# A change to a kernel

A Trainium2 kernel in raw Bass. Each change is traced through the code before it is run; then its result is given, and at the end why.

## The inputs

From the reference program:

~~~python
D_MODEL = 1024
BATCH = 1
SEQ = 512
DEPTH = 1
DEC_BATCH = 8
DEC_SEQ = 4
PAST_LEN = 4096
PAGE_SIZE = 128
W_POOL = D_MODEL // 2
POOL_WINDOWS = (2, 4, 8, 16)
N_POOL_GROUPS = len(POOL_WINDOWS)
POOL_GC = W_POOL // N_POOL_GROUPS
POOL_HIST = max(POOL_WINDOWS) - 1
W_SGU = D_MODEL // 2
SGU_HEADS = 4
SGU_HC = W_SGU // SGU_HEADS
CHUNK = 128
W_CONV = D_MODEL // 2
CONV_WIDTH = 31
CONV_HIST = CONV_WIDTH - 1
N_BRANCH = 3
IN_COLS = W_POOL + 2 * W_SGU + 2 * W_CONV + N_BRANCH * D_MODEL
N_GROUPS = 4
EXPERTS_PER_GROUP = 8
N_EXPERTS = N_GROUPS * EXPERTS_PER_GROUP
TOP_K_INNER = 2
D_EXPERT = D_MODEL // 2
MOE_BLOCK = 128
EPS = 1e-6
kernel_name = 'hybrid_pool_sgu_conv_hmoe_step'
_drawn_inputs = setup_inputs
def setup_inputs(seed: int = 0) -> dict:
    key = jax.random.key(seed)
    ks = jax.random.split(key, 32)
    f32 = jnp.float32
    def nrm(k, shape, scale):
        return jax.random.normal(k, shape, f32) * scale
    L = DEPTH
    return {
        'x_prompt': nrm(ks[0], (BATCH, SEQ, D_MODEL), 1.0),
        'x_sample': nrm(ks[1], (DEC_BATCH, DEC_SEQ, D_MODEL), 1.0),
        'state_pool': nrm(ks[2], (L, DEC_BATCH, POOL_HIST, W_POOL), 1.0),
        'state_conv': nrm(ks[3], (L, DEC_BATCH, CONV_HIST, W_CONV), 0.5),
        'mix_norm_g': 1.0 + nrm(ks[4], (L, D_MODEL), 0.05),
        'w_in': nrm(ks[5], (L, D_MODEL, IN_COLS), D_MODEL ** -0.5),
        'pool_w': nrm(ks[6], (L, N_POOL_GROUPS, POOL_GC, POOL_GC), POOL_GC ** -0.5),
        'pool_scale': 1.0 + nrm(ks[7], (L, W_POOL), 0.1),
        'sgu_norm_g': 1.0 + nrm(ks[8], (L, W_SGU), 0.05),
        'sgu_norm_b': nrm(ks[9], (L, W_SGU), 0.02),
        'sgu_w': nrm(ks[10], (L, SGU_HEADS, CHUNK, CHUNK), CHUNK ** -0.5),
        'sgu_b': 1.0 + nrm(ks[11], (L, SGU_HEADS, CHUNK), 0.1),
        'conv_w': nrm(ks[12], (L, CONV_WIDTH, W_CONV), CONV_WIDTH ** -0.5),
        'conv_b': nrm(ks[13], (L, W_CONV), 0.02),
        'conv_norm_g': 1.0 + nrm(ks[14], (L, W_CONV), 0.05),
        'conv_norm_b': nrm(ks[15], (L, W_CONV), 0.02),
        'w_branch_pool': nrm(ks[16], (L, W_POOL, D_MODEL), W_POOL ** -0.5),
        'w_branch_sgu': nrm(ks[17], (L, W_SGU, D_MODEL), W_SGU ** -0.5),
        'w_branch_conv': nrm(ks[18], (L, W_CONV, D_MODEL), W_CONV ** -0.5),
        'w_out': nrm(ks[19], (L, D_MODEL, D_MODEL), D_MODEL ** -0.5),
        'ffn_norm_g': 1.0 + nrm(ks[20], (L, D_MODEL), 0.05),
        'w_group': nrm(ks[21], (L, D_MODEL, N_GROUPS), D_MODEL ** -0.5),
        'b_group': nrm(ks[22], (L, N_GROUPS), 0.01),
        'w_router': nrm(ks[23], (L, D_MODEL, N_EXPERTS), D_MODEL ** -0.5),
        'b_router': nrm(ks[24], (L, N_EXPERTS), 0.01),
        'w_gate_e': nrm(ks[25], (L, N_EXPERTS, D_MODEL, D_EXPERT), D_MODEL ** -0.5),
        'w_up_e': nrm(ks[26], (L, N_EXPERTS, D_MODEL, D_EXPERT), D_MODEL ** -0.5),
        'w_down_e': nrm(ks[27], (L, N_EXPERTS, D_EXPERT, D_MODEL), D_EXPERT ** -0.5),
        'final_norm_g': 1.0 + nrm(ks[28], (D_MODEL,), 0.05),
    }
def setup_inputs(seed=0):
    import zlib
    import numpy as np
    out = dict(_drawn_inputs(seed))
    spreads = {}
    factors = {'b_router': 4.28}
    for name, (base, spread) in spreads.items():
        noise = np.random.default_rng([zlib.crc32(name.encode()), seed]).standard_normal(out[name].shape)
        drawn = base * np.exp(spread * noise) if base else spread * noise
        out[name] = __import__('jax').numpy.asarray(drawn.astype(out[name].dtype))
    for name, factor in factors.items():
        out[name] = (out[name] * factor).astype(out[name].dtype)
    return out
~~~

## The kernel

This version passes the check below. Parts that the changes do not touch are left out, as marked.

~~~python
from contextlib import ExitStack
import concourse.bass as bass
import concourse.mybir as mybir
import numpy as np
from concourse.alu_op_type import AluOpType as ALU
F32 = mybir.dt.float32
F32R = mybir.dt.float32r
I32 = mybir.dt.int32
ACT = mybir.ActivationFunctionType
AX = mybir.AxisListType.X
P = 128
D = 1024
KD = D // P
W = 512
KW = W // P
SEQ = 512
NSEQ, STEP = 8, 4
NS = NSEQ * STEP
T = SEQ + NS
HT = T // 2
NCH = SEQ // P + 1
PH, CH = 15, 30
TAPS = 31
WINDOWS = (2, 4, 8, 16)
NG, EPG, NE = 4, 8, 32
DE = 512
CAP = 64
MAXB = T // CAP
NOVF = (2 * T - 1) // CAP
NBLK = NE + NOVF
EPS = 1e-6
OFF = 8192.0
PEXT = PH + SEQ + NSEQ * (PH + STEP)
CEXT = CH + SEQ + NSEQ * (CH + STEP)
IN_COLS = W * 5 + 3 * D
def chunk_rows(c):
    return P if c < NCH - 1 else NS
def _columns(parts):
    at, out = 0, {}
    for name, n in parts:
        out[name] = slice(at, at + n)
        at += n
    return out, at
CONST, NCONST = _columns([
# ... lines 45 to 73 left out
def build(nc, d, out):
    ctx = ExitStack()
    with ctx:
        program(nc, d, out, ctx)
def program(nc, d, out, ctx):
    def sb(name, shape, dt=F32):
        return ctx.enter_context(nc.sbuf_tensor(name, shape, dt))
    def next_place():
        return (nc.sbuf_base + 31) // 32 * 32
    def over(name, shape, dt, tensor_at, first=0):
        return nc.alloc_sbuf_tensor_at(name, shape, dt, offset=tensor_at + 4 * first)
    def sem(name):
        return ctx.enter_context(nc.semaphore(name))
# ... lines 87 to 101 left out
    row_a = sb("row_a", [P, T])
    router = sb("router", [P, KD, NG + NE])
    router_b = sb("router_b", [P, NG + NE])
    stat = sb("stat", [P, 112])
# ... lines 106 to 109 left out
    ps = ctx.enter_context(nc.psum_tensor("ps", [P, 8, 512], F32))
# ... lines 111 to 124 left out
    SPARE = (3 * KW * T + 4736) // 2
# ... lines 126 to 137 left out
    xT = xx[:, 0:KD * T].rearrange("p (k t) -> p k t", t=T)
# ... lines 139 to 151 left out
    at = [0]
    def scratch(*shape):
        n = int(np.prod(shape))
        v = mid[:, at[0]:at[0] + n]
        at[0] += n
        assert at[0] <= 4736
        if len(shape) == 2:
            v = v.rearrange("p (a b) -> p a b", b=shape[1])
        return v
# ... lines 161 to 168 left out
    ident = const["ident"]
    MG, PSC, CB, CG, CNB, TAP, FG = 0, 8, 12, 16, 20, 24, 24 + 4 * TAPS
    xn2_dram = nc.dram_tensor("xn2_rows", (T, D), F32, kind="Internal").ap()
    y_dram = nc.dram_tensor("expert_rows", (T * 2 * 2, W), F32, kind="Internal").ap()
    def slot(r):
        return ps[:, 2 * r:2 * r + 2, 0:HT]
    def slot_flat(r, n=T):
        return ps[:, 2 * r:2 * r + 2, :].rearrange("p b n -> p (b n)")[:, 0:n]
    def halves(v):
        return v.rearrange("p (b n) -> p b n", b=2)
    def y_place(c):
        if c < 4:
            return gu0[:].rearrange("p m k f -> p (m k f)")[:, c * 2 * D:(c + 1) * 2 * D]
        return slot1[:, 0:2 * D]
    def halves_at(t, q):
        return t[:, bass.ds(q, 1)].rearrange("p a (b n) -> p (a b) n", b=2)
    logits = scratch(NCH, NG + NE)
# ... lines 186 to 207 left out
    both = scratch(5, 2 * NCH)
# ... lines 209 to 221 left out
    product = sem("product")
    act_took = sem("act_took")
    dve_took = sem("dve_took")
# ... lines 225 to 288 left out
    N_SETUP = KD + 4
    A_SETUP, D_SETUP = KD + 3, KD + 1
    N_PROJ, A_PROJ = N_SETUP + 16, A_SETUP + 16
    N_V, A_V = N_PROJ + NCH, A_PROJ + NCH
    N_G0, A_G0 = N_V + 4, A_V + 4
    N_S, A_S, D_S = N_G0 + 11, A_G0 + 2 + KW, D_SETUP + 5 + KW
    NJ = D // (2 * P)
    N_D1, A_D1, D_D1 = N_S + 8 * (NJ - 1), A_S + 4 * (NJ - 1), D_S + 4 * (NJ - 1)
    N_D2, D_D2 = N_D1 + 6, D_D1 + 6
    N_B, A_B, D_B = N_D2 + 16, A_D1 + 8, D_D2 + 8
    N_O, D_O = N_B + 2 * NCH, D_B + 2 * NCH
    N_T, A_T, D_T = N_O + KD, A_B + KD // 2, D_O + KD // 2
    N_L = N_T + 2
    w_in = d["w_in"][0]
    proj_cols = [3 * W, 3 * W + 256, 4 * W, 4 * W + 256, 0, 256, W, W + 256, 2 * W, 2 * W + 256]
    def gate_pair(b, j):
        return w_in[:, 5 * W + b * D + j * 256:][:, 0:256]
    def branch_pair(b, j):
        return d[("w_branch_pool", "w_branch_sgu", "w_branch_conv")[b]][0][:, j * 256:(j + 1) * 256]
    pairs = [w_in[:, c:c + 256] for c in proj_cols] + [gate_pair(b, 0) for b in range(2)]
    for j in range(NJ):
        pairs += [branch_pair(b, j) for b in range(2)]
        if j + 1 < NJ:
            pairs += [gate_pair(b, j + 1) for b in range(2)]
    for i in range(NJ // 2):
        pairs += [gate_pair(2, 2 * i + c) for c in range(2)] + [branch_pair(2, 2 * i + c) for c in range(2)]
    pairs += [d["w_out"][0][:, j * 256:(j + 1) * 256] for j in range(4)]
    FIRST_G0, FIRST_D1, FIRST_D2 = 10, 12, 12 + 4 * NJ - 2
    FIRST_OUT = len(pairs) - 4
    LATE_TAPS = 3
    EARLY_TAPS = TAPS - LATE_TAPS * (NJ - 1)
    FINAL_ORDER = (0, 1, 2, 3, 4)
    def expert_gu(m, e):
        w = d["w_gate_e" if m == 0 else "w_up_e"][0]
        return w[bass.ds(e, 1)].rearrange("e (h p c) f -> p (e h) (c f)", h=2, c=4)
    def expert_dn(e):
        return d["w_down_e"][0][bass.ds(e, 1)].rearrange("e (h p c) n -> p (e h) (c n)", h=2, c=2)
    @block.sync
    def _(sp):
        for c in range(NCH):
            src = d["x_prompt"][0][c * P:(c + 1) * P] if c < NCH - 1 else d["x_sample"].rearrange("b i n -> (b i) n")
            sp.dma_start(x[0:chunk_rows(c), c], src).then_inc(x_loaded[c], 16)
        sp.dma_start(cst[:], d["shape_constants"]).then_inc(const_loaded, 16)
        sp.dma_start(param_rows[0:124, 0], d["conv_w"][0].rearrange("k (q c) -> (k q) c", c=P)).then_inc(param_loaded, 16)
        for first, name in ((MG, "mix_norm_g"), (PSC, "pool_scale"), (CB, "conv_b"), (CG, "conv_norm_g"),
                            (CNB, "conv_norm_b"), (24, "ffn_norm_g")):
            rows = d[name][0].rearrange("(k c) -> k c", c=P)
            sp.dma_start(param_rows[first:first + rows.shape[0], 1], rows).then_inc(param_loaded, 16)
        for n in range(2):
            sp.dma_start(wring[n], pairs[n].rearrange("(k p) n -> p k n", p=P)).then_inc(wring_loaded[n], 16)
        for a in range(2):
            sp.dma_start(conv_rows[0:120, a], d["state_conv"][0][4 * a:4 * a + 4].rearrange("b i c -> (b i) c")).then_inc(rows_loaded, 16)
        sp.dma_start(pool_rows[0:120], d["state_pool"][0].rearrange("b i c -> (b i) c")).then_inc(rows_loaded, 16)
        sp.dma_start(sgu_w_rows, d["sgu_w"][0].rearrange("h t s -> t h s")).then_inc(rows_loaded, 16)
        sp.wait_ge(zeroed, 1)
        for b in range(NSEQ):
            for h in range(KW):
                sp.dma_start(step_w[b * STEP:(b + 1) * STEP, h, b * STEP:(b + 1) * STEP],
                             d["sgu_w"][0][h, 0:STEP, 0:STEP].rearrange("t s -> s t")).then_inc(step_loaded, 16)
        late = [
# ... lines 349 to 351 left out
            (bias_rows[:], d["sgu_b"][0].partition_broadcast(P)),
            (router[:, :, 0:NG], d["w_group"][0].rearrange("(k p) n -> p k n", p=P)),
            (router[:, :, NG:], d["w_router"][0].rearrange("(k p) n -> p k n", p=P)),
            (router_b[:, 0:NG], d["b_group"][0].partition_broadcast(P)),
            (router_b[:, NG:], d["b_router"][0].partition_broadcast(P)),
        ]
        for dst, src in late:
# ... lines 359 to 361 left out
        for n in range(2, len(pairs)):
            if n == FIRST_D1 + 2:
# ... lines 364 to 368 left out
                for b in range(NSEQ):
                    r = slice(b * STEP, (b + 1) * STEP)
                    sp.dma_start(out["pool_sample"][0][b, PH - STEP:PH], states[r, 1]).then_inc(states_stored, 16)
                    sp.dma_start(out["conv_sample"][0][b, CH - STEP:CH], states[r, 3]).then_inc(states_stored, 16)
# ... lines 373 to 377 left out
            sp.wait_ge(low_ready, n - 1)
            rows = pairs[n].rearrange("(k p) n -> p k n", p=P)
            sp.dma_start(wring[n % 2][:, 0:rows.shape[1]], rows).then_inc(wring_loaded[n % 2], 16)
        def load_gate_up(e, s, m):
            rows = gu[s][:, m].rearrange("p (h c) f -> p h (c f)", h=2)
            sp.dma_start(rows, expert_gu(m, e)).then_inc(gu_loaded[s], 16)
        def load_down(e, s):
            sp.dma_start(dn[s].rearrange("p (h c) n -> p h (c n)", h=2), expert_dn(e)).then_inc(dn_loaded[s], 16)
# ... lines 386 to 403 left out
        def load_expert(e, s, after):
            sp.wait_ge(gu_done, after)
            for m in range(2):
                load_gate_up(e, s, m)
            sp.wait_ge(dn_done, after)
            load_down(e, s)
# ... lines 410 to 427 left out
        for c in (4, 0, 1, 2, 3):
            n = chunk_rows(c)
            sp.dma_start(y_place(c)[0:n], y_rows[c * P:c * P + n]).then_inc(y_loaded[c], 16)
        for i, c in enumerate(FINAL_ORDER):
            sp.wait_ge(final_done, i + 1)
            n = chunk_rows(c)
            dst = out["y_prompt"][0][c * P:(c + 1) * P] if c < NCH - 1 else out["y_sample"].rearrange("b i n -> (b i) n")
            sp.dma_start(dst, x[0:n, c]).then_inc(outs_stored, 16)
        sp.wait_ge(outs_stored, 16 * (1 + NCH))
        sp.wait_ge(states_stored, 16 * (4 + 2 * NSEQ))
    @block.tensor
    def _(pe):
        pe.wait_ge(const_loaded, 16)
        pe.wait_ge(param_loaded, 16 * 7)
        pe.transpose(ps[:, 6, 0:124], param_rows[0:124, 0], ident[0:124, 0:124])
        pe.transpose(ps[:, 6, 124:124 + 32], param_rows[0:32, 1], ident[0:32, 0:32]).then_inc(product, 1)
        pe.wait_ge(x_normed, NCH)
        for k in range(KD):
# ... lines 446 to 449 left out
            for c in range(NCH):
                n = chunk_rows(c)
                last = pe.transpose(ps[:, 2 * (k % 4) + c // 4, (c % 4) * P:(c % 4) * P + n],
                                    x[0:n, c, k * P:(k + 1) * P], ident[0:n, 0:n])
            last.then_inc(product, 1)
        pe.wait_ge(rows_loaded, 16 * 4)
# ... lines 456 to 468 left out
        def column_tiles(s, rhs, kt, r, c):
            high, low = rhs
            for k in range(kt):
                for w, parts in ((w_high[s], (high, low)), (w_low[s], (high,))):
                    for half in range(2):
                        for part in parts:
                            last = pe.matmul(ps[:, 2 * r + half, 0:HT], w[:, k, c * P:(c + 1) * P],
                                             part[:, k, half * HT:(half + 1) * HT],
                                             start=(k == 0 and len(parts) == 2 and part is high),
                                             stop=(k == kt - 1 and len(parts) == 1))
            return last
# ... lines 480 to 490 left out
        def token_chunks(lhs, w, s):
            for c in range(NCH):
                n = chunk_rows(c)
                for k in range(KD):
                    last = pe.matmul(ps[0:n, c, s * 256:(s + 1) * 256], lhs[:, k, c * P:c * P + n], w[:, k],
                                     start=(k == 0), stop=(k == KD - 1))
                if s == 1:
                    last.then_inc(product, 1)
            if s == 0:
                last.then_inc(half_rows, 1)
        def token_chunks(lhs, s, tiles_ready=None):
            high, low = lhs
            for c in range(NCH):
                n = chunk_rows(c)
                for k in range(KD):
                    if c == 0 and k >= KD - 2 and tiles_ready is not None:
                        pe.wait_ge(tiles_ready, k + 1)
                    for part, w in ((high, w_high[s]), (high, w_low[s]), (low, w_high[s])):
                        last = pe.matmul(ps[0:n, c, s * 256:(s + 1) * 256], part[:, k, c * P:c * P + n], w[:, k],
                                         start=(k == 0 and part is high and w is w_high[s]),
                                         stop=(k == KD - 1 and part is low))
                if s == 1:
                    last.then_inc(product, 1)
            if s == 0:
                last.then_inc(half_rows, 1)
# ... lines 516 to 519 left out
        for g in range(4):
# ... lines 521 to 524 left out
            column_tiles(g // 2, xs, KD, (g + 3) % 4, g % 2).then_inc(product, 1)
        for n, (rows, prompt, sample) in enumerate([
            (PH, lambda q: proj[:, 8 + q, SEQ - PH:SEQ], lambda q: proj[:, 8 + q, SEQ:T]),
            (CH, lambda q: cext[:, q, SEQ:SEQ + CH], lambda q: proj[:, q, SEQ:T]),
        ]):
# ... lines 530 to 533 left out
            for q in range(KW):
                pe.transpose(ps[0:rows, bank, q * P:(q + 1) * P], prompt(q), ident)
                last = pe.transpose(ps[0:NS, bank + 1, q * P:(q + 1) * P], sample(q), ident)
            last.then_inc(product, 1)
        pe.wait_ge(act_took, A_G0)
# ... lines 539 to 554 left out
        for g in range(KW):
            r = (g + 2) % 4
            pe.wait_ge(dve_took, D_SETUP + g + 2)
            for half in range(2):
                last = pe.matmul(ps[:, 2 * r + half, 0:HT], pool_w[:, g], pool_d[:, g, half * HT:(half + 1) * HT],
                                 start=True, stop=True)
            last.then_inc(product, 1)
        def branches(i, first_slot):
            for b in range(4):
# ... lines 564 to 569 left out
                elif b < 3:
                    pe.wait_ge(act_took, A_D1 - 2 + b)
                else:
                    pe.wait_ge(dve_took, D_D1 + 1)
                column_tiles(b // 2, (y_high[b // 2], y_low[b // 2]), KW, (first_slot + b) % 4, b % 2).then_inc(product, 1)
        def channel_sum(r, src):
            for half in range(2):
                for q in range(KW):
                    last = pe.matmul(ps[:, 2 * r + half, 0:HT], const["ones"], src[:, q, half * HT:(half + 1) * HT],
                                     start=(q == 0), stop=(q == KW - 1))
            last.then_inc(product, 1)
# ... lines 581 to 589 left out
        pe.wait_ge(act_took, A_D1 - 3)
        channel_sum(0, yc)
        branches(NJ - 1, 1)
        pe.wait_ge(squared, KW)
        pe.wait_ge(dve_took, D_D1 + 2)
        channel_sum(1, squares)
        with pe.Fori(0, NJ // 2) as i:
            for g in range(4):
                if g % 2 == 0:
                    pe.wait_ge(low_ready, i * 4 + (FIRST_D2 + g // 2 + 1))
                pe.wait_ge(dve_took, i * 4 + (D_D2 - 3 + g))
                column_tiles(g // 2, xs, KD, (g + 2) % 4, g % 2).then_inc(product, 1)
            pe.wait_ge(conv_low, KW)
            for b in range(4):
                if b % 2 == 0:
                    pe.wait_ge(low_ready, i * 4 + (FIRST_D2 + 2 + b // 2 + 1))
                pe.wait_ge(act_took, i * 4 + (A_D1 + b + 1))
                column_tiles(b // 2, (y_high[2], y_low[2]), KW, (b + 2) % 4, b % 2).then_inc(product, 1)
        pe.wait_ge(merged_low, KD - 2)
        with pe.Fori(0, 2) as i:
            for s in range(2):
                pe.wait_ge(low_ready, i * 2 + (FIRST_OUT + s + 1))
                if s == 0:
                    pe.wait_ge(dve_took, i * NCH + D_B)
                token_chunks((m_high, m_low), s, merged_low)
        def logit_part(k):
            pe.wait_ge(*((act_took, A_B + k // 2 + 1) if k % 2 == 0 else (dve_took, D_O + k // 2 + 1)))
            for half in range(2):
                last = pe.matmul(ps[0:NG + NE, 6 + half, 0:HT], router[:, k], xT[:, k, half * HT:(half + 1) * HT],
                                 start=(k == 0), stop=(k == KD - 1))
            return last
        for k in range(KD):
            pe.wait_ge(dve_took, D_B + NCH + min(2 * k + 2, NCH) if k < 3 else D_O)
            if k >= 3:
                pe.wait_ge(*((act_took, A_B + (k - 3) // 2 + 1) if k % 2 == 1 else (dve_took, D_O + (k - 3 + 1) // 2)))
            for c in range(NCH):
                n = chunk_rows(c)
                last = pe.transpose(ps[:, 2 * (k % 3) + c // 4, (c % 4) * P:(c % 4) * P + n],
                                    x[0:n, c, k * P:(k + 1) * P], ident[0:n, 0:n])
            last.then_inc(product, 1)
            if k >= 1:
                logit_part(k - 1)
        logit_part(KD - 1).then_inc(product, 1)
        pe.wait_ge(dve_took, D_T + 1)
        for c in range(NCH):
            n = chunk_rows(c)
            last = pe.transpose(ps[0:n, 0, c * (NG + NE):(c + 1) * (NG + NE)], row_a[0:NG + NE, c * P:c * P + n],
                                ident[0:NG + NE, 0:NG + NE])
        last.then_inc(product, 1)
        pe.wait_ge(chosen, 1)
        pe.matmul(ps[:, 2, 0:NCH * NE], const["before"], chosen_mask.rearrange("p c e -> p (c e)"), start=True, stop=True)
        pe.matmul(ps[:, 3, 0:NCH * NE], const["ones"], chosen_mask.rearrange("p c e -> p (c e)"),
                  start=True, stop=True).then_inc(product, 1)
        pe.wait_ge(tables_in, 1)
        for c in range(2 * NCH):
            last = pe.matmul(ps[:, 4, 0:2 * NBLK], at_place[:, c], in_block[:, c], start=(c == 0), stop=(c == 2 * NCH - 1))
        last.then_inc(product, 1)
        def turn_rows(e, s, turn, free):
            pe.wait_ge(xg_loaded[s], turn * 16 + 16)
            if free is not None:
                pe.wait_ge(xgT_ready, free)
            v = xg[s].rearrange("p (m c) -> p m c", c=4)
            for c in range(4):
                last = pe.transpose(ps[:, s, c * P:(c + 1) * P], v[:, :, c], ident)
            last.then_inc(xg_turned, 1)
        def gate_up(e, s, w, loads, free):
            pe.wait_ge(xgT_ready, e + 1)
            pe.wait_ge(gu_loaded[w], loads * 32)
            if free is not None:
                pe.wait_ge(hid_ready, free)
            for k in range(KD):
                for g in range(2):
                    last = pe.matmul(ps[g * CAP:(g + 1) * CAP, 2 + s].rearrange("p (m f) -> p m f", m=2),
                                     xgT[s][:, k % 4, (k // 4) * CAP:(k // 4 + 1) * CAP],
                                     gu[w][:, :, k, g * 256:(g + 1) * 256], start=(k == 0), stop=(k == KD - 1))
            last.then_inc(gu_done, 1)
        def turn_hidden(e, s, turn, free):
            pe.wait_ge(hid_ready, e + 1)
            if free is not None:
                pe.wait_ge(hT_ready, free)
            v = hid[s].rearrange("p (m c) -> p m c", c=2)
            for c in range(2):
                last = pe.transpose(ps[:, 4 + s, c * P:(c + 1) * P], v[:, :, c], ident)
            last.then_inc(hid_turned, 1)
        def down(e, s, w, loads, free):
            pe.wait_ge(hT_ready, e + 1)
            pe.wait_ge(dn_loaded[w], loads * 16)
            if free is not None:
                pe.wait_ge(yo_ready, free)
            for k in range(4):
                for g in range(2):
                    last = pe.matmul(ps[g * CAP:(g + 1) * CAP, 6 + s], hT[s][:, k % 2, (k // 2) * CAP:(k // 2 + 1) * CAP],
                                     dn[w][:, k, g * W:(g + 1) * W], start=(k == 0), stop=(k == 3))
            last.then_inc(dn_done, 1)
        pe.wait_ge(routed, 1)
        turn_rows(0, 0, 0, None)
        turn_rows(1, 1, 0, None)
        gate_up(0, 0, 0, 1, None)
        for e in range(2):
            gate_up(e + 1, 1 - e, e + 1, 1, 1 if e else None)
            turn_hidden(e, e, 0, None)
            down(e, e, e, 1, None)
            turn_rows(e + 2, e, 1, e + 1)
        turn_hidden(2, 0, 1, 1)
        down(2, 0, 2, 1, 1)
        with pe.Fori(0, NE // 2 - 2) as i:
            for w in range(2):
                e = 2 * i + 3 + w
                gate_up(e, 1 - w, w, i + 2, e - 1)
                turn_rows(e + 1, w, i + 2, e)
                turn_hidden(e, 1 - w, i + 1 + w, e - 1)
                down(e, 1 - w, w, i + 2, e - 1)
        e = NE - 1
        gate_up(e, 1, 0, NE // 2, e - 1)
        turn_hidden(e, 1, e // 2, e - 1)
        down(e, 1, 0, NE // 2, e - 1)
        n_over = pe.value_load(ovf[0:1, NOVF:NOVF + 1], min_val=0, max_val=NOVF)
        with pe.Fori(0, NOVF) as j:
            with pe.If(n_over > j):
                turn_rows(NE + j, 0, NE // 2 + j, NE + j)
                gate_up(NE + j, 0, 0, NE // 2 + 1 + j, NE + j)
                turn_hidden(NE + j, 0, NE // 2 + j, NE + j)
                down(NE + j, 0, 0, NE // 2 + 1 + j, NE + j)
    @block.scalar
    def _(act):
        n_own = [0]
        def own(instruction):
            n_own[0] += 1
            instruction.then_inc(act_step, 1)
            act.wait_ge(act_step, n_own[0])
        def high_part(s, turn, kt=KD):
            act.wait_ge(wring_loaded[s], turn * 16 + 16)
            nc.scalar.copy(w_high[s][:, 0:kt], wring[s][:, 0:kt]).then_inc(high_ready, 1)
        act.wait_ge(zeroed, 2)
        for c in range(NCH):
            n = chunk_rows(c)
            act.wait_ge(x_loaded[c], 16)
            own(nc.scalar.activation(junk[0:n], x[0:n, c], ACT.Square, accum_out=stat[0:n, c:c + 1]))
        nc.scalar.copy(stat[:, 10:10 + NCH], stat[:, 0:NCH]).then_inc(mean_sq, 1)
        act.wait_ge(root_in, 1)
        nc.scalar.activation(stat[:, 5:5 + NCH], stat[:, 0:NCH], ACT.Sqrt).then_inc(root, 1)
        act.wait_ge(product, 1)
        nc.scalar.copy(param[:, TAP:TAP + 4 * TAPS], ps[:, 6, 0:124])
        nc.scalar.copy(param[:, FG:FG + KD], ps[:, 6, 148:156])
        nc.scalar.copy(param[:, 0:24], ps[:, 6, 124:148]).then_inc(act_took, 1)
        act.wait_ge(act_took, 1)
        for k in range(KD):
# ... lines 737 to 739 left out
        for q in range(KW):
            last = nc.scalar.copy(
                cext[:, q, CH + SEQ:].rearrange("p (b i) -> p b i", i=CH + STEP)[:, :, 0:CH],
                ps[:, 4 + q // 2, (q % 2) * 240:(q % 2) * 240 + 240].rearrange("p (b i) -> p b i", i=CH))
        last.then_inc(act_took, 1)
        act.wait_ge(product, KD + 3)
        nc.scalar.copy(pool_hist.rearrange("p q t -> p (q t)"), ps[:, 6, 0:480]).then_inc(act_took, 1)
        high_part(1, 0)
        def take_projections(lo, hi):
            with act.Fori(lo, hi) as i:
                for r in range(4):
                    act.wait_ge(product, i * 4 + (N_SETUP + r + 1))
                    nc.scalar.copy(halves_at(proj, i * 4 + r), slot(r)).then_inc(act_took, 1)
                    if r % 2 == 1:
                        high_part(r // 2, i + 1)
# ... lines 755 to 761 left out
        for c in range(NCH):
            n = chunk_rows(c)
            act.wait_ge(product, N_PROJ + c + 1)
            nc.scalar.copy(vn[0:n, c], ps[0:n, c]).then_inc(act_took, 1)
        high_part(1, 5)
        def take_gate(g, r):
            return nc.scalar.activation(halves(gates[:, g]), slot(r), ACT.Sigmoid).then_inc(act_took, 1)
        for g in range(4):
            act.wait_ge(product, N_V + g + 1)
# ... lines 771 to 773 left out
            if g == 0:
                act.wait_ge(root_in, 2)
                nc.scalar.activation(stat[:, 20:20 + NCH], stat[:, 15:15 + NCH], ACT.Sqrt).then_inc(root, 1)
        for n, rows in enumerate((PH, CH)):
            act.wait_ge(product, N_G0 + n + 1)
            bank = (6, 0)[n]
            nc.scalar.copy(states[0:rows, 2 * n], ps[0:rows, bank])
            nc.scalar.copy(states[0:NS, 2 * n + 1], ps[0:NS, bank + 1]).then_inc(act_took, 1)
        for g in range(KW):
            act.wait_ge(product, N_G0 + 7 + g + 1)
            nc.scalar.activation(halves(y_high[0][:, g]), slot((g + 2) % 4), ACT.Identity,
                                 scale=param[:, PSC + g:PSC + g + 1]).then_inc(act_took, 1)
        act.wait_ge(sgu_done, 2 * KW)
        for h in range(KW):
            nc.scalar.copy(y_high[1][:, h], yb[:, h]).then_inc(sgu_high, 1)
        with act.Fori(0, NJ - 1) as i:
            for b in range(2):
# ... lines 791 to 798 left out
        for q in range(KW):
            act.wait_ge(*((centred, q + 1) if q < KW - 1 else (dve_took, D_D1 + 1)))
            nc.scalar.activation(squares[:, q], yc[:, q], ACT.Square).then_inc(squared, 1)
        for b in range(2):
            act.wait_ge(product, N_D1 + 1 + 2 * b + 2)
            high_part(b, FIRST_D2 // 2)
        act.wait_ge(dve_took, D_D2)
        nc.scalar.activation(row_a[:], row_a[:], ACT.Sqrt).then_inc(root, 1)
        for q in range(KW):
            act.wait_ge(swish_in, q + 1)
# ... lines 809 to 812 left out
        for q in range(KW):
            act.wait_ge(yc_done, q + 1)
            nc.scalar.copy(y_high[2][:, q], yc[:, q]).then_inc(conv_high, 1)
        with act.Fori(0, NJ // 2) as i:
            for g in range(4):
# ... lines 818 to 821 left out
                    high_part(g // 2, i * 2 + (FIRST_D2 // 2 + 1), KW)
            for b in range(4):
                if b % 2 == 1:
                    act.wait_ge(product, i * 8 + (N_D2 + 4 + b + 1))
                    high_part(b // 2, i * 2 + (FIRST_D2 // 2 + 2))
                act.wait_ge(merged_done, i * 4 + b + 1)
                nc.scalar.copy(m_high[:, bass.ds(i * 4 + b, 1)].rearrange("p a t -> p (a t)"),
                               merged[:, bass.ds(i * 4 + b, 1)].rearrange("p a t -> p (a t)")).then_inc(merged_high, 1)
        act.wait_ge(half_rows, 2)
        high_part(0, FIRST_OUT // 2 + 1)
        act.wait_ge(product, N_B + NCH)
        high_part(1, FIRST_OUT // 2 + 1)
        for i in range(2):
            for c in range(NCH):
                n = chunk_rows(c)
                act.wait_ge(dve_took, D_B + i * NCH + c + 1)
                if i == 1 and c == NCH - 1:
                    act.wait_ge(product, N_O + 1)
                    nc.scalar.copy(xT[:, 0], slot_flat(0)).then_inc(act_took, 1)
                own(nc.scalar.activation(junk_h[0:n], x[0:n, c, i * W:(i + 1) * W], ACT.Square,
                                         accum_out=stat[0:n, 30 + i * NCH + c:][:, 0:1]))
        nc.scalar.copy(stat[:, 40:50], stat[:, 30:40]).then_inc(mean_sq, 1)
        for k in range(2, KD, 2):
            act.wait_ge(product, N_O + k + 1)
            nc.scalar.copy(xT[:, k], slot_flat(k % 3)).then_inc(act_took, 1)
        act.wait_ge(root_in, 3)
        nc.scalar.activation(stat[:, 55:60], stat[:, 50:55], ACT.Sqrt).then_inc(root, 1)
        act.wait_ge(rstd_in, 1)
        for c in range(NCH):
            n = chunk_rows(c)
            nc.scalar.activation(xn2[0:n, c], x[0:n, c], ACT.Identity, scale=stat[0:n, 60 + c:61 + c]).then_inc(h_scaled, 1)
        act.wait_ge(exp_in, 1)
        nc.scalar.activation(group_exp, group_exp, ACT.Exp).then_inc(exp_done, 1)
        act.wait_ge(exp_in, 2)
        nc.scalar.activation(pair_exp, pair_exp, ACT.Exp).then_inc(exp_done, 1)
        def silu(e, s, turn, free):
            act.wait_ge(gu_done, e + 1)
            if free is not None:
                act.wait_ge(hid_ready, free)
            nc.scalar.activation(sig[s], ps[:, 2 + s, 0:256], ACT.Silu).then_inc(sig_ready, 1)
        def take_hidden(e, s, turn, free):
            act.wait_ge(hid_turned, e + 1)
            if free is not None:
                act.wait_ge(dn_done, free)
            nc.scalar.copy(hT[s].rearrange("p c m -> p (c m)"), ps[:, 4 + s, 0:256]).then_inc(hT_ready, 1)
        def take_output(e, s, turn, free):
            act.wait_ge(dn_done, e + 1)
            if free is not None:
                act.wait_ge(scattered[s], turn * 16)
            nc.scalar.copy(yo[s], ps[:, 6 + s]).then_inc(yo_ready, 1)
        for e in range(2):
            for stage in (silu, take_hidden, take_output):
                stage(e, e, 0, None)
        with act.Fori(1, NE // 2) as i:
            for s in range(2):
# ... lines 877 to 884 left out
        for c in FINAL_ORDER:
            n = chunk_rows(c)
            act.wait_ge(*((summed, c + 1) if c < NCH - 1 else (pool_summed, 1)))
            own(nc.scalar.activation(flat_y[0:n, 0:D], x[0:n, c], ACT.Square, accum_out=stat[0:n, 60 + c:61 + c]))
            nc.scalar.activation(stat[0:n, 65 + c:66 + c], stat[0:n, 60 + c:61 + c], ACT.Sqrt,
                                 scale=1.0 / D, bias=stat[0:n, 95:96]).then_inc(final_root, 1)
    @block.vector
    def _(dve):
        v = nc.vector
        n_own = [0]
        def own(instruction):
            n_own[0] += 1
            instruction.then_inc(dve_step, 1)
            dve.wait_ge(dve_step, n_own[0])
        def wide(a, shape):
            return a.broadcast_to(shape)
        dve.wait_ge(mean_sq, 1)
        v.tensor_scalar(stat[:, 0:NCH], stat[:, 10:10 + NCH], 1.0 / D, EPS, ALU.mult, ALU.add).then_inc(root_in, 1)
        dve.wait_ge(root, 1)
        own(v.reciprocal(stat[:, 10:10 + NCH], stat[:, 5:5 + NCH]))
        for c in range(NCH):
            n = chunk_rows(c)
            v.tensor_scalar(x[0:n, c], x[0:n, c], stat[0:n, 10 + c:11 + c], None, ALU.mult).then_inc(x_normed, 1)
        for k in range(KD):
            dve.wait_ge(act_took, 1 + k + 1)
# ... lines 910 to 917 left out
        for k in range(KD):
            v.tensor_scalar(router[:, k], router[:, k], param[:, FG + k:FG + k + 1], None, ALU.mult)
        dve.wait_ge(zeroed, 3)
        for q in range(KW):
# ... lines 922 to 927 left out
        def tap(k, n_before):
            for q in range(KW):
                w = param[:, bass.ds(k * KW + (TAP + q), 1)]
                for part, (src, acc) in enumerate((
                    (cext[:, q, bass.ds(k, SEQ)], yc[:, q, 0:SEQ]),
                    (cext[:, q, CH + SEQ:].rearrange("p (b i) -> p b i", i=CH + STEP)[:, :, bass.ds(k, STEP)],
                     yc[:, q, SEQ:T].rearrange("p (b i) -> p b i", i=STEP)),
                )):
                    if n_before is None:
                        last = v.tensor_scalar(acc, src, w, param[:, CB + q:CB + q + 1], ALU.mult, ALU.add)
                    else:
                        dve.wait_ge(tap_step, n_before * (2 * KW) + (1 - 2 * KW + 2 * q + part))
                        last = v.scalar_tensor_tensor(acc, src, w, acc, ALU.mult, ALU.add)
                    last.then_inc(tap_step, 1)
        for k in range(EARLY_TAPS):
            tap(k, k if k else None)
        mv = stat[:, 96:106].rearrange("p (c m) -> p c m", m=2)
        bn6 = stat[:, 106:112]
        for c in range(NCH):
            n = chunk_rows(c)
            dve.wait_ge(act_took, A_PROJ + c + 1)
            own(v.bn_stats(bn6[0:n], vn[0:n, c]))
            own(v.bn_aggr(mv[0:n, c], bn6[0:n]))
        v.tensor_scalar(stat[:, 15:15 + NCH], mv[:, :, 1], EPS, None, ALU.add).then_inc(root_in, 1)
        dve.wait_ge(late_loaded, 16 * 8)
        dve.wait_ge(root, 2)
        own(v.reciprocal(stat[:, 25:25 + NCH], stat[:, 20:20 + NCH]))
        for c in range(NCH):
            n = chunk_rows(c)
            own(v.tensor_scalar(vn[0:n, c], vn[0:n, c], mv[0:n, c, 0:1], stat[0:n, 25 + c:26 + c], ALU.subtract, ALU.mult))
            own(v.tensor_tensor(vn[0:n, c], vn[0:n, c], sgu_rows[0:n, 0], ALU.mult))
            v.tensor_tensor(vn[0:n, c], vn[0:n, c], sgu_rows[0:n, 1], ALU.add).then_inc(v_normed, 1)
# ... lines 960 to 975 left out
        for g in range(KW):
            dve.wait_ge(act_took, A_S - KW + g + 1)
            v.scalar_tensor_tensor(halves(y_low[0][:, g]), slot((g + 2) % 4), param[:, PSC + g:PSC + g + 1],
                                   halves(y_high[0][:, g].bitcast(F32)), ALU.mult, ALU.subtract).then_inc(dve_took, 1)
        def merge(i, first_slot, taken):
            dve.wait_ge(act_took, i * 4 + A_S)
            for b in range(4):
                m = halves_at(merged, i * 2 + b % 2)
                t = halves(tmp[b % 2][:, 0:T])
                dve.wait_ge(product, i * 8 + (N_S + b + 1) if first_slot == 0 else N_D1 + 1 + b + 1)
                v.tensor_tensor(m if b < 2 else t, slot((first_slot + b) % 4), halves(gates[:, b]), ALU.mult).then_inc(dve_took, 1)
                if b >= 2:
                    dve.wait_ge(dve_took, i * 4 + (taken + b + 1))
                    v.tensor_tensor(m, m, t, ALU.add).then_inc(merged_part, 1)
            dve.wait_ge(merged_part, i * 2 + 2)
# ... lines 991 to 995 left out
        dve.wait_ge(tap_step, 2 * KW * TAPS)
        v.memset(stat[:, 95:96], EPS).then_inc(conv_done, 1)
        dve.wait_ge(product, N_D1 + 1)
        for q in range(KW):
            v.scalar_tensor_tensor(halves(yc[:, q]), slot(0), -1.0 / W, halves(yc[:, q]), ALU.mult, ALU.add).then_inc(
                centred if q < KW - 1 else dve_took, 1)
        merge(NJ - 1, 1, D_S + 1)
        dve.wait_ge(product, N_D2)
        v.tensor_scalar(halves(row_a[:]), slot(1), 1.0 / W, EPS, ALU.mult, ALU.add).then_inc(dve_took, 1)
        dve.wait_ge(root, 3)
        own(v.reciprocal(row_a[:], row_a[:]))
        for q in range(KW):
            own(v.tensor_tensor(yc[:, q], yc[:, q], row_a[:], ALU.mult))
            v.tensor_scalar(yc[:, q], yc[:, q], param[:, CG + q:CG + q + 1], param[:, CNB + q:CNB + q + 1],
                            ALU.mult, ALU.add).then_inc(swish_in, 1)
# ... lines 1011 to 1017 left out
        with dve.Fori(0, NJ // 2) as i:
            for b in range(4):
                m = halves_at(merged, i * 4 + b)
                t = halves(tmp[b % 2][:, 0:T])
                dve.wait_ge(act_took, i * 4 + (A_D1 + b + 1))
                dve.wait_ge(product, i * 8 + (N_D2 + 4 + b + 1))
                v.tensor_tensor(t, slot((b + 2) % 4), halves(gates[:, b]), ALU.mult).then_inc(dve_took, 1)
                dve.wait_ge(dve_took, i * 4 + (D_D2 + b + 1))
                v.tensor_tensor(m, m, t, ALU.add).then_inc(merged_done, 1)
                dve.wait_ge(merged_high, i * 4 + b + 1)
                v.tensor_tensor(halves_at(m_low, i * 4 + b), m, halves_at(m_high, i * 4 + b).bitcast(F32),
                                ALU.subtract).then_inc(merged_low, 1)
        dve.wait_ge(merged_done, KD)
        dve.wait_ge(x_again, 32)
        for i in range(2):
            for c in range(NCH):
                n = chunk_rows(c)
                dve.wait_ge(product, N_B + i * NCH + c + 1)
                v.tensor_tensor(x[0:n, c, i * W:(i + 1) * W], ps[0:n, c], x[0:n, c, i * W:(i + 1) * W],
                                ALU.add).then_inc(dve_took, 1)
        for k in range(1, KD, 2):
            dve.wait_ge(product, N_O + k + 1)
            v.tensor_copy(xT[:, k], slot_flat(k % 3)).then_inc(dve_took, 1)
            if k == 1:
                dve.wait_ge(mean_sq, 2)
                own(v.tensor_tensor(stat[:, 50:55], stat[:, 40:45], stat[:, 45:50], ALU.add))
                v.tensor_scalar(stat[:, 50:55], stat[:, 50:55], 1.0 / D, EPS, ALU.mult, ALU.add).then_inc(root_in, 1)
        dve.wait_ge(root, 4)
        v.reciprocal(stat[:, 60:65], stat[:, 55:60]).then_inc(rstd_in, 1)
        dve.wait_ge(rstd_in, 1)
        own(v.memset(logits, 0.0))
        dve.wait_ge(product, N_T + 1)
        v.tensor_copy(halves(row_a[0:NG + NE]), ps[0:NG + NE, 6:8, 0:HT]).then_inc(dve_took, 1)
        dve.wait_ge(product, N_T + 2)
        lg = ps[:, 0, 0:NCH * (NG + NE)].rearrange("p (c e) -> p c e", c=NCH)
        for c in range(NCH):
            n = chunk_rows(c)
            last = v.scalar_tensor_tensor(logits[0:n, c], lg[0:n, c], stat[0:n, 60 + c:61 + c], router_b[0:n], ALU.mult, ALU.add)
        own(last)
        def s5(i):
            return small[:, i]
        def w5(i, n):
            return wide(small[:, i].unsqueeze(2), [P, NCH, n])
        def c5(name, n):
            return wide(const[name].unsqueeze(1), [P, NCH, n])
        gl, el = logits[:, :, 0:NG], logits[:, :, NG:]
        own(v.tensor_reduce(s5(1), gl, AX, ALU.max))
        v.tensor_tensor(group_exp, gl, w5(1, NG), ALU.subtract).then_inc(exp_in, 1)
        own(v.tensor_tensor(cand[:, :, 0:NG], gl, w5(1, NG), ALU.not_equal))
        own(v.scalar_tensor_tensor(cand[:, :, 0:NG], cand[:, :, 0:NG], 64.0, c5("group", NG), ALU.mult, ALU.add))
        own(v.tensor_reduce(s5(2), cand[:, :, 0:NG], AX, ALU.min))
        own(v.tensor_tensor(cand, c5("group_of", NE), w5(2, NE), ALU.is_equal))
        own(v.tensor_tensor(masked, el, cand, ALU.mult))
        own(v.tensor_scalar(cand, cand, -1.0, 1e30, ALU.add, ALU.mult))
        own(v.tensor_tensor(masked, masked, cand, ALU.add))
        for k in range(2):
            own(v.tensor_reduce(s5(3 + k), masked, AX, ALU.max))
            own(v.tensor_tensor(cand, masked, w5(3 + k, NE), ALU.not_equal))
            own(v.scalar_tensor_tensor(cand, cand, 64.0, c5("expert", NE), ALU.mult, ALU.add))
            own(v.tensor_reduce(s5(5 + k), cand, AX, ALU.min))
            own(v.tensor_tensor(one_hot[k], c5("expert", NE), w5(5 + k, NE), ALU.is_equal))
            if k == 0:
                own(v.scalar_tensor_tensor(masked, one_hot[0], -1e31, masked, ALU.mult, ALU.add))
        v.tensor_tensor(pair_exp, s5(4), s5(3), ALU.subtract).then_inc(exp_in, 1)
        own(v.tensor_tensor(chosen_mask, one_hot[0], one_hot[1], ALU.add))
# ... lines 1083 to 1099 left out
        def b10(i, n):
            return wide(both[:, i].unsqueeze(2), [P, 2 * NCH, n])
        def c10(name, n):
            return wide(const[name].unsqueeze(1), [P, 2 * NCH, n])
# ... lines 1104 to 1110 left out
        own(v.tensor_reduce(both[:, 2], by_step, AX, ALU.add))
        own(v.scalar_tensor_tensor(both[:, 3], both[:, 2], -float(CAP), both[:, 0], ALU.mult, ALU.add))
        own(v.tensor_tensor(at_place, c10("place", P), b10(3, P), ALU.is_equal))
        own(v.tensor_tensor(both[:, 4], both[:, 1], both[:, 2], ALU.add))
# ... lines 1115 to 1126 left out
        dve.wait_ge(product, N_L + 2)
        rows = ps[:, 4, 0:2 * NBLK]
        own(v.tensor_scalar(empty, rows, 0.0, OFF, ALU.is_equal, ALU.mult))
        own(v.scalar_tensor_tensor(empty, empty, const["half"], rows, ALU.add, ALU.add))
        v.tensor_scalar(block_rows[:], empty, -2.0, None, ALU.add).then_inc(routed, 1)
        def take_rows(e, s, turn, free):
            dve.wait_ge(xg_turned, e + 1)
            if free is not None:
                dve.wait_ge(gu_done, free)
            v.tensor_copy(xgT[s].rearrange("p c m -> p (c m)"), ps[:, s]).then_inc(xgT_ready, 1)
        def times_up(e, s, turn, free):
            dve.wait_ge(sig_ready, e + 1)
            if free is not None:
                dve.wait_ge(hid_turned, free)
            v.tensor_tensor(hid[s], sig[s], ps[:, 2 + s, 256:512], ALU.mult).then_inc(hid_ready, 1)
        dve.wait_ge(xn2_stored, 16 * NCH)
        take_rows(0, 0, 0, None)
        for e in range(2):
            take_rows(e + 1, 1 - e, e, None if e == 0 else 1)
            times_up(e, e, 0, None)
        with dve.Fori(1, NE // 2 - 1) as i:
# ... lines 1148 to 1155 left out
        with dve.Fori(0, NOVF) as j:
            with dve.If(n_over > j):
                take_rows(NE + j, 0, NE // 2 + j, NE + j)
                times_up(NE + j, 0, NE // 2 + j, NE + j)
        own(v.memset(stat[:, 95:96], EPS))
        dve.wait_ge(norm_rows_loaded, 32)
        def last_sum(c):
            dve.wait_ge(y_loaded[c], 16)
            yr = y_place(c).rearrange("p (k n) -> p k n", k=2)
            own(v.scalar_tensor_tensor(x[:, c], yr[:, 0], gate_of[:, 0, c:c + 1], x[:, c], ALU.mult, ALU.add))
            v.scalar_tensor_tensor(x[:, c], yr[:, 1], gate_of[:, 1, c:c + 1], x[:, c], ALU.mult, ALU.add).then_inc(summed, 1)
        def last_norm(c):
            n = chunk_rows(c)
            dve.wait_ge(final_root, FINAL_ORDER.index(c) + 1)
            own(v.reciprocal(stat[0:n, 70 + c:71 + c], stat[0:n, 65 + c:66 + c]))
            v.scalar_tensor_tensor(x[0:n, c], x[0:n, c], stat[0:n, 70 + c:71 + c], final_row[0:n], ALU.mult, ALU.mult).then_inc(final_done, 1)
        last_sum(0)
        last_sum(1)
# ... lines 1174 to 1181 left out
    def _(pool):
        g = nc.gpsimd
        n_own = [0]
        def own(instruction):
            n_own[0] += 1
            instruction.then_inc(pool_step, 1)
            pool.wait_ge(pool_step, n_own[0])
        g.memset(step_w, 0.0).then_inc(zeroed, 1)
        g.memset(stat[:], 1.0).then_inc(zeroed, 1)
        g.memset(cext[:, :, 0:CH], 0.0).then_inc(zeroed, 1)
        def low_part(s, n, kt=KD):
            if not (isinstance(n, int) and n == 0):
                pool.wait_ge(high_ready, n)
            g.tensor_tensor(w_low[s][:, 0:kt], wring[s][:, 0:kt], w_high[s][:, 0:kt].bitcast(F32), ALU.subtract).then_inc(low_ready, 1)
        def window_sums(q):
            pool.wait_ge(act_took, A_SETUP + 8 + q + 1)
            p_q = proj[:, 2 * KW + q]
            own(g.memset(tmp[0][:, 0:PH], 0.0))
            own(g.tensor_copy(tmp[0][:, PH:PH + SEQ], p_q[:, 0:SEQ]))
            ext = tmp[0][:, PH + SEQ:].rearrange("p (b i) -> p b i", i=PH + STEP)
            own(g.tensor_copy(ext[:, :, 0:PH], pool_hist[:, q].rearrange("p (b i) -> p b i", i=PH)))
            own(g.tensor_copy(ext[:, :, PH:], p_q[:, SEQ:T].rearrange("p (b i) -> p b i", i=STEP)))
            for level in range(q + 1):
                src, dst, shift = tmp[level % 2], tmp[(level + 1) % 2], 1 << level
                own(g.tensor_tensor(dst[:, shift:], src[:, shift:], src[:, 0:PEXT - shift], ALU.add))
                own(g.tensor_copy(dst[:, 0:shift], src[:, 0:shift]))
        def less_token(q):
            s = tmp[(q + 1) % 2]
            w = float(WINDOWS[q])
            own(g.tensor_scalar(pool_d[:, q, 0:SEQ], s[:, PH:PH + SEQ], 1 / w, None, ALU.mult))
            own(g.tensor_tensor(pool_d[:, q, 0:16], s[:, PH:PH + 16], const["count"][:, 16 * q:16 * q + 16], ALU.mult))
            own(g.tensor_scalar(pool_d[:, q, SEQ:T].rearrange("p (b i) -> p b i", i=STEP),
                                s[:, PH + SEQ:].rearrange("p (b i) -> p b i", i=PH + STEP)[:, :, PH:], 1 / w, None, ALU.mult))
            g.tensor_tensor(pool_d[:, q], pool_d[:, q], proj[:, 2 * KW + q], ALU.subtract).then_inc(pool_done, 1)
# ... lines 1216 to 1249 left out
        def gather(e, s, turn, free):
            if free is not None:
                pool.wait_ge(xg_turned, free)
                pool.sem_inc(waits_met, 1)
            g.tensor_copy(idx_now[:, s:s + 1], block_rows[:, bass.ds(e, 1)]).then_inc(gather_idx[s], 1)
            pool.wait_ge(gather_idx[s], turn + 1)
            pool.sem_inc(waits_met, 1)
            pool.indirect_dma_start(xg[s], None, xn2_dram.rearrange("t (h n) -> (t h) n", h=2),
                                    bass.IndirectOffsetOnAxis(ap=idx_now[:, s:s + 1], axis=0),
                                    bounds_check=2 * T - 1, oob_is_err=False).then_inc(xg_loaded[s], 16)
        def scatter(e, s, turn, free):
            if free is not None:
                pool.wait_ge(scattered[s], turn * 16)
                pool.sem_inc(waits_met, 1)
            g.tensor_copy(idx_now[:, 2 + s:3 + s], block_rows[:, bass.ds(NBLK + e, 1)]).then_inc(scatter_idx[s], 1)
            pool.wait_ge(scatter_idx[s], turn + 1)
            pool.wait_ge(yo_ready, e + 1)
            pool.sem_inc(waits_met, 1)
            pool.indirect_dma_start(y_dram, bass.IndirectOffsetOnAxis(ap=idx_now[:, 2 + s:3 + s], axis=0), yo[s], None,
                                    bounds_check=4 * T - 1, oob_is_err=False).then_inc(scattered[s], 16)
# ... lines 1270 to 1289 left out
        rows = y_place(NCH - 1)[0:NS].rearrange("p (k n) -> p k n", k=2)
# ... lines 1291 to 1296 left out
INPUTS = [
# ... lines 1298 to 1302 left out
OUTPUTS = [
# ... lines 1304 to 1307 left out
def kernel(**inputs):
    import concourse.bacc as bacc
    from concourse.bass_utils import run_bass_kernel_spmd
    nc = bacc.Bacc("TRN2", target_bir_lowering=False, num_devices=1)
    arrays = {name: np.ascontiguousarray(inputs[name]) for name in INPUTS}
    arrays["shape_constants"] = shape_constants()
    d = {name: nc.dram_tensor("in_" + name, a.shape, F32, kind="ExternalInput").ap() for name, a in arrays.items()}
    out = {name: nc.dram_tensor("out_" + name, shape, F32, kind="ExternalOutput").ap() for name, shape in OUTPUTS}
    build(nc, d, out)
    result = run_bass_kernel_spmd(nc, [{"in_" + name: a for name, a in arrays.items()}], core_ids=[0]).results[0]
    return tuple(result["out_" + name] for name, _ in OUTPUTS)
~~~

## The check

Each version is built for the chip and then run in the instruction-level simulator with its race detector on. The run must end, and the outputs must be finite and agree with the reference within bounds. A version can fail by a data race, a semaphore race, a deadlock, NaN or inf, wrong values, a read of memory that it has not written, or a refusal by the build. The simulator fills memory that was never written with NaN and refuses most reads of bytes that still belong to an earlier tile.

## Change 1, to the kernel above

~~~diff
--- before.py
+++ after.py
@@ -318,6 +318,7 @@
     LATE_TAPS = 3
     EARLY_TAPS = TAPS - LATE_TAPS * (NJ - 1)
     FINAL_ORDER = (0, 1, 2, 3, 4)
+    logit_halves = [(slice(0, NG + NE), slice(0, 2 * P)), (slice(CAP, CAP + NG + NE), slice(2 * P, T))]
     def expert_gu(m, e):
         w = d["w_gate_e" if m == 0 else "w_up_e"][0]
         return w[bass.ds(e, 1)].rearrange("e (h p c) f -> p (e h) (c f)", h=2, c=4)
@@ -614,8 +615,8 @@
                 token_chunks((m_high, m_low), s, merged_low)
         def logit_part(k):
             pe.wait_ge(*((act_took, A_B + k // 2 + 1) if k % 2 == 0 else (dve_took, D_O + k // 2 + 1)))
-            for half in range(2):
-                last = pe.matmul(ps[0:NG + NE, 6 + half, 0:HT], router[:, k], xT[:, k, half * HT:(half + 1) * HT],
+            for half, (rows, tokens) in enumerate(logit_halves):
+                last = pe.matmul(ps[rows, 6 + half, 0:tokens.stop - tokens.start], router[:, k], xT[:, k, tokens],
                                  start=(k == 0), stop=(k == KD - 1))
             return last
         for k in range(KD):
@@ -631,10 +632,12 @@
                 logit_part(k - 1)
         logit_part(KD - 1).then_inc(product, 1)
         pe.wait_ge(dve_took, D_T + 1)
+        pe.wait_ge(act_took, A_T + 1)
         for c in range(NCH):
             n = chunk_rows(c)
-            last = pe.transpose(ps[0:n, 0, c * (NG + NE):(c + 1) * (NG + NE)], row_a[0:NG + NE, c * P:c * P + n],
-                                ident[0:NG + NE, 0:NG + NE])
+            rows = logit_halves[0 if c < 2 else 1][0]
+            last = pe.transpose(ps[0:n, 0 if c < 2 else 1, c * (NG + NE):(c + 1) * (NG + NE)], row_a[rows, c * P:c * P + n],
+                                ident[rows, rows])
         last.then_inc(product, 1)
         pe.wait_ge(chosen, 1)
         pe.matmul(ps[:, 2, 0:NCH * NE], const["before"], chosen_mask.rearrange("p c e -> p (c e)"), start=True, stop=True)
@@ -683,8 +686,8 @@
             last.then_inc(dn_done, 1)
         pe.wait_ge(routed, 1)
         turn_rows(0, 0, 0, None)
+        gate_up(0, 0, 0, 1, None)
         turn_rows(1, 1, 0, None)
-        gate_up(0, 0, 0, 1, None)
         for e in range(2):
             gate_up(e + 1, 1 - e, e + 1, 1, 1 if e else None)
             turn_hidden(e, e, 0, None)
@@ -846,6 +849,9 @@
             nc.scalar.copy(xT[:, k], slot_flat(k % 3)).then_inc(act_took, 1)
         act.wait_ge(root_in, 3)
         nc.scalar.activation(stat[:, 55:60], stat[:, 50:55], ACT.Sqrt).then_inc(root, 1)
+        act.wait_ge(product, N_T + 1)
+        rows, tokens = logit_halves[1]
+        nc.scalar.copy(row_a[rows, tokens], ps[rows, 7, 0:T - 2 * P]).then_inc(act_took, 1)
         act.wait_ge(rstd_in, 1)
         for c in range(NCH):
             n = chunk_rows(c)
@@ -1047,12 +1053,13 @@
         dve.wait_ge(rstd_in, 1)
         own(v.memset(logits, 0.0))
         dve.wait_ge(product, N_T + 1)
-        v.tensor_copy(halves(row_a[0:NG + NE]), ps[0:NG + NE, 6:8, 0:HT]).then_inc(dve_took, 1)
+        rows, tokens = logit_halves[0]
+        v.tensor_copy(row_a[rows, tokens], ps[rows, 6, 0:2 * P]).then_inc(dve_took, 1)
         dve.wait_ge(product, N_T + 2)
-        lg = ps[:, 0, 0:NCH * (NG + NE)].rearrange("p (c e) -> p c e", c=NCH)
         for c in range(NCH):
             n = chunk_rows(c)
-            last = v.scalar_tensor_tensor(logits[0:n, c], lg[0:n, c], stat[0:n, 60 + c:61 + c], router_b[0:n], ALU.mult, ALU.add)
+            rows = ps[0:n, 0 if c < 2 else 1, c * (NG + NE):(c + 1) * (NG + NE)]
+            last = v.scalar_tensor_tensor(logits[0:n, c], rows, stat[0:n, 60 + c:61 + c], router_b[0:n], ALU.mult, ALU.add)
         own(last)
         def s5(i):
             return small[:, i]
~~~

### Trace

1. The diff, hunk by hunk.
- Hunk 1: adds `logit_halves`: half 0 is partitions 0:36, tokens 0:256; half 1 is partitions 64:100, tokens 256:544.
- Hunk 2: `logit_part` writes `ps[0:36, 6, 0:256]` and `ps[64:100, 7, 0:288]`, where before both halves were 272 columns on partitions 0:36.
- Hunk 3: PE gains `wait_ge(act_took, A_T + 1)`. The logit transposes read `row_a[rows, ...]` with `ident[rows, rows]` and write bank 0 for c < 2, bank 1 otherwise.
- Hunk 4: `gate_up(0, ...)` moves ahead of `turn_rows(1, ...)`; banks 0, 1, 2; `xg_turned`, `xgT_ready`, `gu_done`.
- Hunk 5: ACT gains a wait on `product` N_T + 1 and a copy from bank 7 to `row_a[64:100, 256:544]`, incrementing `act_took`.
- Hunk 6: the DVE copy shrinks to bank 6, half 0. The logits are read per chunk from bank 0 or 1.

2. Shapes. NG + NE = 36, CAP = 64, T = 544. 256 and 288 fp32 columns both fit a 512-column bank. The output of half 1 starts at partition 64. The Trainium skill, "TensorE: Matmul & The Clock Gate", allows tile positions at 0/32/64/96, the column being the output's start partition; `gate_up` with `ps[g * CAP:(g + 1) * CAP, 2 + s]` uses the same position. The two groups sit in banks 6 and 7, so `start=(k == 0)` of one leaves the other's written bits alone.

3. Semaphore counts. A_T = A_B + 4. From A_B, ACT increments `act_took` for `xT[:, 0]` (A_B + 1) and for k = 2, 4, 6 (A_B + 2 to A_B + 4), matching `logit_part`'s wait `A_B + k // 2 + 1`. The new copy is therefore A_T + 1, the value PE waits for. D_T = D_O + 4 covers k = 1, 3, 5, 7, and the DVE copy remains D_T + 1. `product`: eight transpose groups give N_O + 1 to N_O + 8 = N_T, `logit_part(KD - 1)` gives N_T + 1, the logit transposes N_T + 2 = N_L. Could a later wait on `act_took` be met early by the extra increment? No printed wait exceeds A_T + 1, and the printed ACT stages afterwards use other semaphores.

4. Can the new ACT wait form a cycle? ACT order: xT copies, wait `root_in` 3, Sqrt (`root` 4), wait `product` N_T + 1, copy, wait `rstd_in`. N_T + 1 needs `act_took` A_B + 4 (k = 6, issued earlier on ACT) and `dve_took` D_O + 4 (k = 7). DVE reaches k = 7 needing only `mean_sq` 2 and `product` N_O + 8, neither behind the new wait. DVE's wait on `root` 4 is fed by the Sqrt before it. PE waits for D_T + 1 and A_T + 1, both of which need only N_T + 1 from PE. The chain runs forward.

5. Bank sharing while evacuating. DVE reads bank 6, partitions 0:36; ACT reads bank 7, partitions 64:100. Different banks, both after N_T + 1, which rides on the last matmul (k = 7, half 1). Matmuls complete in program order, so bank 6 is finished too. The next printed writers of banks 6 and 7 are `down`, after the waits on D_T + 1 and A_T + 1.

6. `row_a` hazards. ACT's write to `row_a[64:100, 256:544]` follows DVE's reads `tensor_tensor(yc[:, q], yc[:, q], row_a[:])`, each wrapped in `own`, then later `dve_took` increments that PE waits on before N_T + 1. The earlier ACT Sqrt on `row_a` is ordered by `root` 3 through the same chain. The two new writes cover disjoint partitions.

7. Transposes by chunk. c = 0, 1: `row_a[0:36, 0:128]`, `[0:36, 128:256]`, written by DVE; outputs bank 0, columns 0:36, 36:72. c = 2, 3: `row_a[64:100, 256:384]`, `[384:512]`; c = 4 (n = 32): `[512:544]`; all inside ACT's write; outputs bank 1, columns 72:108, 108:144, 144:180. `ident[64:100, 64:100]` is a 36-wide identity block on the same partitions as the data, provided `ident` is the full 128 identity, as `pe.transpose(..., v[:, :, c], ident)` implies; `shape_constants` is left out. Token offsets agree: bank 7 column j holds token 256 + j and lands at `row_a` column 256 + j.

8. Row tiles. The Trainium skill, "PSUM — Partial Sum Buffer", warns that two TensorE writes from different row tiles must not reach one bank together. Row position 0 (c < 2) writes bank 0, row position 64 writes bank 1, so they are kept apart. Is bank 1 free? `slot_flat(0)` spans banks 0 and 1 (544 columns), read for k = 0, 3, 6. k = 6 is ACT's A_B + 4, covered by the wait on A_T + 1; k = 3 is D_O + 2, covered by D_T + 1. The DVE reads use matching bank, columns and `0:n` rows after N_T + 2, with one PSUM tensor input. The next write to bank 1, `turn_rows(1)`, follows `chosen` and `routed`, which DVE issues after `own(last)` and a chain of `own` steps.

9. The reorder in hunk 4. PE now: `turn_rows(0)` (`xg_turned` 1), `gate_up(0)` waits `xgT_ready` 1 and `gu_loaded[0]` 32, then `turn_rows(1)` waits `xg_loaded[1]` 16. DVE `take_rows(0)` needs `xg_turned` 1 and `xn2_stored`, neither from `turn_rows(1)`. Next `take_rows(1, 1, 0, None)` waits `xg_turned` 2 before `times_up(0)`; `turn_rows(1)` has `free=None` and does not need `hid_ready`. In `gather`, a `free=None` call waits on nothing from PE; a gather behind `gu_done` or `xg_turned` 1 would also be released. The call order of gathers (lines 1270 to 1289) and the first expert loads (lines 386 to 403 and 410 to 427) are left out. A stall would need the slot-0 gate/up load to wait on `xg_turned` 2; the printed `load_expert` waits only on `gu_done` and `dn_done`, with counts unchanged by the swap.

10. Races from the reorder: `turn_rows(1)` writes bank 1 while ACT reads bank 2 (`silu`) and DVE has finished bank 0. Bank 2's earlier content, read for routing, precedes `routed`. Each of `xg_turned` and `gu_done` keeps its own increment order.

11. Weighing. Every count matches its wait, every read has a writer under its name, and the row tiles land in separate banks. The riskiest new access is the transpose of `row_a[64:100]` into bank 1, closed by `pe.wait_ge(act_took, A_T + 1)`, which orders both its input and the last ACT read of bank 1. The residual risk is a build refusal of the partition-64 transpose, then the omitted load order. The forecast is a pass.

Verdict before the run: it passes the check (chance of passing: 85 in 100).

### Result

The version passed the check.

## Why change 1 passed

A near version failed with a data race:

~~~text
PsumBankConflict: PSUM bank conflict (core 0): PE WRITE(ps) and the earlier PE WRITE(ps) both use PSUM bank 0, partitions 0-31, and nothing orders them: the earlier instruction is PE instruction #3392 and engine PE is only synchronized with PE instructions through #3390. PSUM collision: two Tensor Engine matmuls from different row tiles (stationary operands at SBUF partitions 0 and 64, tiling mode 64x128) write the same PSUM bank quadrant (partitions 0-127 and 0-127) without ordering. The PE array runs different row tiles of one tiling mode concurrently; on trn2 this is NRT error 1004 (PSUM_COLLISION) at 4 or more fp32 columns per matmul and silently wrong sums at 1-2 columns.
[cut]
~~~

From that version to this one:

~~~diff
--- before.py
+++ after.py
@@ -637,5 +637,5 @@
             n = chunk_rows(c)
             rows = logit_halves[0 if c < 2 else 1][0]
-            last = pe.transpose(ps[0:n, 0, c * (NG + NE):(c + 1) * (NG + NE)], row_a[rows, c * P:c * P + n],
+            last = pe.transpose(ps[0:n, 0 if c < 2 else 1, c * (NG + NE):(c + 1) * (NG + NE)], row_a[rows, c * P:c * P + n],
                                 ident[rows, rows])
         last.then_inc(product, 1)
@@ -1057,8 +1057,8 @@
         v.tensor_copy(row_a[rows, tokens], ps[rows, 6, 0:2 * P]).then_inc(dve_took, 1)
         dve.wait_ge(product, N_T + 2)
-        lg = ps[:, 0, 0:NCH * (NG + NE)].rearrange("p (c e) -> p c e", c=NCH)
         for c in range(NCH):
             n = chunk_rows(c)
-            last = v.scalar_tensor_tensor(logits[0:n, c], lg[0:n, c], stat[0:n, 60 + c:61 + c], router_b[0:n], ALU.mult, ALU.add)
+            rows = ps[0:n, 0 if c < 2 else 1, c * (NG + NE):(c + 1) * (NG + NE)]
+            last = v.scalar_tensor_tensor(logits[0:n, c], rows, stat[0:n, 60 + c:61 + c], router_b[0:n], ALU.mult, ALU.add)
         own(last)
         def s5(i):
~~~

The change splits the logits over two partition ranges, so the five logit transposes take `row_a[rows, ...]` and `ident[rows, rows]` from partition 0 for c = 0, 1 and from partition 64 for c = 2, 3, 4. These are two row tiles of the PE array. The deciding rule is in the Trainium skill, "PSUM — Partial Sum Buffer": different row tiles may not write one PSUM bank at the same time, and software has to keep them apart. The message states the same rule.

The near version kept `ps[0:n, 0, ...]` for every chunk, with no wait inside the loop. The message names two PE writes to bank 0 from stationary operands at partitions 0 and 64, likely the transposes of c = 1 and c = 2. Disjoint columns (36:72 and 72:108) do not help, since the conflict goes by bank and quadrant. The original kernel had the same destination, protected because all five transposes read `row_a[0:NG + NE, ...]`, one row tile.

`ps[0:n, 0 if c < 2 else 1, ...]` gives each row tile its own bank, and the VectorE read follows it with the same expression. Bank 1 is free: its last readers, the copies of `slot_flat(0)` for k = 3 and 6, fall under the waits for D_T + 1 and A_T + 1. Behaviour on the chip: not run.

The trace in hindsight. Step 8 decided the case: it cited the row-tile rule and found position 0 in bank 0 and position 64 in bank 1, the exact line that the near version lacked. Steps 3 and 4 recount correctly: A_T = A_B + 4, D_T = D_O + 4, N_T = N_O + 8. Step 7 rested on the left-out `shape_constants` for `ident`, step 9 on the left-out gather order and first expert loads, step 3 on printed waits only. The result settles these for the simulator, along with the doubt over a build refusal of the partition-64 transpose.

To carry over. When a change moves the SBUF operands of some matmuls or transposes in one loop to another start partition such as 64, list the PSUM bank that each row position writes. Two row positions of one tiling mode that would write the same PSUM bank quadrant need separate banks or quadrants, operands moved to one row position, or a wait for the earlier write's completion or an explicit drain between them, and the reader of the results must use the same bank expression.
